# A change to a kernel

A Trainium2 kernel in raw Bass. Each change is traced through the code before it is run; then its result is given, and at the end why.

## The inputs

From the reference program:

~~~python
D_MODEL = 1024
BATCH = 1
SEQ = 512
DEPTH = 2
CHUNK = 64
QBLOCK = 128
HEAD_DIM = 64
EPS = 1e-6
H_FOX = 8
H_CHK = 8
N_LEFT_CHUNKS = 8
BAND = (N_LEFT_CHUNKS + 1) * CHUNK
REL_CLIP = 256
N_REL = CHUNK - 1 + REL_CLIP + 1
FORGET_BIAS = 3.0
H_SB = 8
H_MLA = 8
Q_LORA = 384
KV_LORA = 256
NOPE_DIM = 64
ROPE_DIM = 32
V_DIM = 64
ROPE_THETA = 10000.0
D_FF = 4 * D_MODEL
N_EVEN = (DEPTH + 1) // 2
N_ODD = DEPTH // 2
W_FOX = H_FOX * HEAD_DIM
W_CHK = H_CHK * HEAD_DIM
W_SB = H_SB * HEAD_DIM
W_MLA = H_MLA * V_DIM
SPLIT_AB = [W_FOX, W_FOX, W_FOX, H_FOX, W_CHK, W_CHK, W_CHK]
SPLIT_CD = [W_SB, W_SB, W_SB, Q_LORA, KV_LORA, ROPE_DIM]
IN_AB = sum(SPLIT_AB)
IN_CD = sum(SPLIT_CD)
MIX_AB = W_FOX + W_CHK
MIX_CD = W_SB + W_MLA
DEPTH_2 = 1
NORM_EPS = 1e-6
NEG_INF = -1e30
FORCE_SCORE = 1e9
DIFF_HEADS = 4
DIFF_VDIM = 2 * HEAD_DIM
DIFF_Q_BLOCK = 128
NSA_HEADS = 8
NSA_KV_GROUPS = 2
NSA_HPG = NSA_HEADS // NSA_KV_GROUPS
CMP_LEN = 32
CMP_STRIDE = 16
SEL_LEN = 64
WINDOW = 512
def setup_inputs(seed=0):
    out = dict(first_inputs(seed))
    for name, value in second_inputs(seed + 1).items():
        if name != "x":
            out[name + "_2"] = value
    return out
def setup_inputs(seed=0):
    import zlib
    import numpy as np
    out = dict(_drawn_inputs(seed))
    spreads = {}
    factors = {'rel_bias': 2.786,
     'q_norm': 8.0,
     'kv_norm': 5.384,
     'attn_norm_g_2': 4.949,
     'diff_subln_g_2': 7.46,
     'cmp_pe_k_2': 8.0,
     'cmp_pe_v_2': 3.51,
     'ffn_norm_g_2': 4.114,
     'final_norm_g_2': 2.808}
    for name, (base, spread) in spreads.items():
        noise = np.random.default_rng([zlib.crc32(name.encode()), seed]).standard_normal(out[name].shape)
        drawn = base * np.exp(spread * noise) if base else spread * noise
        out[name] = jnp.asarray(drawn.astype(out[name].dtype))
    for name, factor in factors.items():
        out[name] = (out[name] * factor).astype(out[name].dtype)
    return out
~~~

## The kernel

This version passes the check below. Parts that the changes do not touch are left out, as marked.

~~~python
from contextlib import ExitStack, contextmanager
import numpy as np
import concourse.bass as bass
from concourse import mybir
F32 = mybir.dt.float32
F32R = mybir.dt.float32r
I32 = mybir.dt.int32
ALU = mybir.AluOpType
ACT = mybir.ActivationFunctionType
X = mybir.AxisListType.X
P = 128
S = 512
D = 1024
KT = D // P
# ... lines 15 to 18 left out
EPS = 1e-6
# ... lines 20 to 23 left out
QK_SCALE = HEAD ** -0.5
# ... lines 25 to 39 left out
CONST_COLS = [("ident", 128), ("causal", 128), ("strict", 128), ("chunk", 128),
# ... lines 41 to 43 left out
    at, out = 0, {}
# ... lines 45 to 48 left out
PC, N_PARAM = columns(PARAM_COLS)
CO, N_CONST = columns(CONST_COLS)
class Count:
    def __init__(self):
        self.now, self.loops, self.skip = 0, [], 0
    def at(self, off=0, scale=1):
        value = self.now * scale + off
        for i, per in self.loops:
            value = i * (per * scale) + value
        return value
# ... lines 59 to 65 left out
def ring(tiles, slot):
    idle, banks = [2, slot, 1 - slot], {}
    for name, p, j, n in tiles:
        if j == 0:
            banks[name, p] = idle.pop(0)
        if j >= n - 1:
            last = banks[name, p]
# ... lines 73 to 83 stand in the diff
        with eng.Fori(0, times) as i:
            start = {name: self.named[name].now for name in per}
            before = {name: self.named[name].now for name in self.NAMES}
            for name, by in per.items():
                self.named[name].loops.append((i, by))
            yield i
            for name in self.NAMES:
# ... lines 91 to 94 left out
        for name, by in per.items():
            self.named[name].now = start[name] + times * by
AB_ITEMS = [(name, p, 8) for p in range(8) for name in "vqk"]
AB_AHEAD, AB_STEPS, HALF, TURN_AT = 30, 32, 3, 5
TABLES = {8: 0, 11: 1, 19: 2, 23: 3}
def units(items, low, high):
    at = 0
# ... lines 102 to 108 left out
def half(s, side):
    low = AB_AHEAD + (2 * s + side) * HALF
# ... lines 111 to 115 left out
    at, out = CD_AHEAD, {}
# ... lines 117 to 177 left out
def build(nc, slabs, x_in, params_in, consts_in, pos1_in, pos2_in, rel_in, lam_in, y_out):
    n_slabs = slabs.shape[0]
    rel_rows = nc.dram_tensor("rel_rows", (8, E_LEN), F32, kind="Internal").ap()
    with ExitStack() as stack:
        def sb(name, shape, dt=F32, scope=stack):
            return scope.enter_context(nc.sbuf_tensor(name, [P] + list(shape), dt))
        def sem(name):
            return stack.enter_context(nc.semaphore(name))
        G = stack.enter_context(nc.psum_tensor("gemm_banks", [P, 3, S], F32))
        SC = stack.enter_context(nc.psum_tensor("score_banks", [P, 4, S], F32))
        OB = stack.enter_context(nc.psum_tensor("out_bank", [P, S], F32))
# ... lines 189 to 194 left out
        consts, params = sb("consts", [N_CONST]), sb("params", [N_PARAM])
# ... lines 196 to 207 left out
        tmp = sb("tmp", [4, S])
        small = sb("small", [32])
# ... lines 210 to 213 left out
        rstd, rstd_in = sb("rstd", [S]), sb("rstd_in", [S])
        gain2 = sb("gain2", [KT])
        region = ExitStack()
        fox = sb("fox", [S], F32R, region)
        fox_of = sb("fox_of", [4, P], F32R, region)
        table, causal_ab = sb("table", [2, 2, S], F32, region), sb("causal_ab", [S], F32, region)
# ... lines 220 to 255 left out
        sq, acc, acc2 = sb("sq", [2, S], F32, region), sb("acc", [S], F32, region), sb("acc2", [S], F32, region)
# ... lines 257 to 263 left out
        region.close()
        hold = stack.enter_context(nc.sbuf_tensor("region_n", [P, 4 * S], F32))
        del hold
        ident, ones = consts[:, CO["ident"]], consts[:, CO["ones"]]
        x_landed = [sem(f"x_landed{j}") for j in range(KT)]
        small_landed, pos_landed, params_landed = sem("small_landed"), sem("pos_landed"), sem("params_landed")
        forget_split, forget_full, forget_in = sem("forget_split"), sem("forget_full"), sem("forget_in")
        neg_b_ready, fox_hi, eps_ready = sem("neg_b_ready"), sem("fox_hi"), sem("eps_ready")
        zeros_ready = sem("zeros_ready")
        rel_landed, rel_stored, t_landed = sem("rel_landed"), sem("rel_stored"), sem("t_landed")
        raw_landed = [sem("raw_landed0"), sem("raw_landed1")]
        slab_hi, slab_split = sem("slab_hi"), sem("slab_split")
# ... lines 276 to 282 stand in the diff
        t_ready, y_stored = sem("t_ready"), sem("y_stored")
        gained_out, y_ready = sem("gained_out"), sem("y_ready")
        angles_ready, sines_ready = sem("angles_ready"), sem("sines_ready")
        gates_soft, lam_in_ready, lam_exp = sem("gates_soft"), sem("lam_sums"), sem("lam_exp")
        h32_ready, w1_used, kr_ready = sem("h32_ready"), sem("w1_used"), sem("kr_ready")
        x2_ready, blk_ready, blk_hi_ready = sem("x2_ready"), sem("blk_ready"), sem("blk_hi_ready")
        logits_ready, pc_exp, pc_ready = sem("logits_ready"), sem("pc_exp"), sem("pc_ready")
        slab_used = sem("slab_used")
        halved, blk_lo_ready = sem("halved"), sem("blk_lo_ready")
        hid_exp, hid_ready, gate_exp = sem("hid_exp"), sem("hid_ready"), sem("gate_exp")
        sub_sq, sub_rstd, sub_scaled = sem("sub_sq"), sem("sub_rstd"), sem("sub_scaled")
        out_copied = sem("out_copied")
        scored, maxed, weighed = sem("scored"), sem("maxed"), sem("weighed")
        shared, evened, flipped = sem("shared"), sem("evened"), sem("flipped")
        taken, valued = sem("taken"), sem("valued")
        norm_full, mean_ready, gate_ready = sem("norm_full"), sem("mean_ready"), sem("gate_ready")
# ... lines 299 to 301 left out
        def _(sp):
# ... lines 303 to 305 left out
            sp.dma_start(consts[:, :], consts_in).then_inc(small_landed, 16)
# ... lines 307 to 323 left out
        def _(pool):
            with pool.Fori(0, n_slabs // 2) as i:
                for j in range(2):
                    for k in range(2):
                        part = slice(k * (SLAB // 2), (k + 1) * (SLAB // 2))
                        pool.wait_ge(slab_hi, i * 4 + (2 * j + k + 1))
                        pool.tensor_tensor(w_lo[:, j, part], raw[:, j, part], w_hi[:, j, part].bitcast(F32),
                                           ALU.subtract).then_inc(slab_split, 1)
            if n_slabs % 2:
                for k in range(2):
                    part = slice(k * (SLAB // 2), (k + 1) * (SLAB // 2))
                    pool.wait_ge(slab_hi, 2 * n_slabs + k - 1)
                    pool.tensor_tensor(w_lo[:, 0, part], raw[:, 0, part], w_hi[:, 0, part].bitcast(F32),
                                       ALU.subtract).then_inc(slab_split, 1)
        @block.tensor
        def _(pe):
# ... lines 340 to 365 left out
            def norm_sum(squares, sums=None, bank=1):
                c.acc.now += squares
                pe.wait_ge(acc_ready, c.acc.at())
                pe.matmul(OB[:, :] if bank else SC[:, 3, :], ones, (acc if sums is None else sums)[:, :], start=True,
                          stop=True).then_inc(norm_full, 1)
# ... lines 371 to 373 left out
            for kt in range(KT):
                pe.wait_ge(act_lo, c.lo.at(kt + 1))
# ... lines 376 to 388 left out
            pe.wait_ge(small_landed, 16)
# ... lines 390 to 407 left out
            def products(low, high):
                for name, p, j, n in units(AB_ITEMS, low, high):
                    at = ab_banks[name, p]
                    if name == "vt":
                        pe.wait_ge(gemm_free, done["v", p])
                        bank = open_ring(at)
                        for t in range(NB):
                            last = pe.transpose(bank[:, t * P:(t + 1) * P], VT[:, t * P:(t + 1) * P], ident)
                        close_ring(last, at, name, p)
                        continue
                    bank = open_ring(at) if j == 0 else G[:, at, :]
                    if j % 4 == 0:
                        pe.wait_ge(slab_split, c.slab.at(1 + j // 4, 2))
                    last = product(bank, j, P, h_hi[:, j, :], h_lo[:, j, :], j == 0, j == n - 1)
                    if j == n - 1:
                        close_ring(last, at, name, p)
                        c.slab.now += 1
            def block_of(s):
                return s // 4, s % 4, s % 2, (s % 4 + 1) * P
            def scores(s):
                p, i, b, w = block_of(s)
                if s >= 2:
                    pe.wait_ge(taken, s - 1)
                if i == 0:
# ... lines 432 to 438 stand in the diff
                        pe.matmul(SC[:, 2 * b + head, 0:w], fox_of[rows, p, :], fox[rows, 0:w],
                                  start=True, stop=False, skip_group_check=True)
                for head in range(2):
                    rows = slice(HEAD * head, HEAD * (head + 1))
                    pe.matmul(SC[:, 2 * b + head, 0:w], q_t[rows, p % 2, i * P:w], k_t[rows, p % 2, 0:w],
                              start=(p >= 4), stop=True, skip_group_check=True).then_inc(scored, 1)
            def flip(s):
                p, i, b, w = block_of(s)
                pe.wait_ge(evened, 2 * (s + 1))
                for head in range(2):
                    for j in range(i + 1):
                        last = pe.transpose(SC[:, 2 * b + head, j * P:(j + 1) * P],
                                            probs[:, b, head, j * P:(j + 1) * P], ident)
                last.then_inc(flipped, 1)
            def values(s):
                p, i, b, w = block_of(s)
                pe.wait_ge(taken, s + 1)
                if i == 0:
                    pe.wait_ge(gemm_free, done["vt", p])
                    if p >= 1:
                        pe.wait_ge(act_lo, c.lo.at(p))
                for j in range(i + 1):
                    for head in range(2):
                        chans = slice(HEAD * head, HEAD * (head + 1))
                        last = pe.matmul(OB[chans, i * P:w], V[:, p % 2, j, chans],
# ... lines 464 to 467 left out
            def early_out(n, low, high):
# ... lines 469 to 471 left out
                for kt in range(low, high):
                    if kt % 4 == 0:
                        pe.wait_ge(slab_split, c.slab.at(2 * n + 1 + kt // 4, 2))
                    pe.wait_ge(act_lo, c.lo.at(kt + 1))
# ... lines 476 to 486 left out
            def beside(s, side):
                if s in EARLY:
                    if s == min(EARLY) and side == 0:
                        c.gemm.settle(ab_after)
# ... lines 491 to 499 stand in the diff
                beside(s, 0)
                if s >= 1:
                    flip(s - 1)
                beside(s, 1)
# ... lines 504 to 508 left out
            c.lo.now += KT
            c.gemm.now += 2
            c.slab.now += 2
            def project_out(hi, lo, tiles=KT):
                for n in range(KT):
                    gemm_slab(hi, lo, tiles)
            def mlp():
# ... lines 516 to 525 left out
                with c.loop(pe, 3, slab=16, gemm=16, lo=8):
# ... lines 527 to 734 left out
            def e_half(h):
                for name, p, j, n in E_PLAN.get(h, ()):
                    if n == 1:
                        e_turn(name, p)
                    else:
                        e_tile(name, p, j, n)
# ... lines 741 to 813 left out
            for n in range(KT):
                gemm_slab(h_hi, h_lo)
                if n == 0:
                    pe.wait_ge(act_lo, c.lo.at(KT))
# ... lines 818 to 842 left out
            pe.wait_ge(acc_ready, c.acc.at(KT - 1))
            pe.matmul(OB[:, :], ones, acc[:, :], start=True, stop=False)
            pe.wait_ge(sq_ready, c.acc.at(KT))
            pe.matmul(OB[:, :], ones, sq[:, (c.acc.now + KT - 1) % 2, :], start=False, stop=True).then_inc(norm_full, 1)
        @block.scalar
        def _(act):
            c = Counts()
            def split(off=2):
# ... lines 851 to 855 left out
                for k in range(2):
                    part = slice(k * (SLAB // 2), (k + 1) * (SLAB // 2))
                    act.activation(w_hi[:, m % 2, part], raw[:, m % 2, part], ACT.Copy).then_inc(slab_hi, 1)
# ... lines 859 to 862 left out
            def link(ins):
                ins.then_inc(act_step, 1)
                c.link.now += 1
                act.wait_ge(act_step, c.link.at())
            def square(src, scale=1.0):
                if c.acc.past(1):
                    act.wait_ge(acc_ready, c.acc.at(-1))
# ... lines 870 to 878 stand in the diff
                act.activation(h_hi[:, j, :], x[:, j, :], ACT.Copy, scale=gains[:, j:j + 1]).then_inc(act_hi, 1)
                c.hi.now += 1
            def gains_of(name):
                return params[:, PC[name]]
            def round_norm(hi, tiles):
                for j in range(tiles):
                    act.wait_ge(h32_ready, c.h32.at(1))
                    act.activation(hi[:, j, :], tmp[:, j % 2, :], ACT.Copy).then_inc(act_hi, 1)
                    c.h32.now += 1
                    c.hi.now += 1
# ... lines 889 to 915 left out
            def products(low, high):
                for name, p, j, n in units(AB_ITEMS, low, high):
                    if name == "vt":
                        c.gemm.now += 1
                    elif j == n - 1:
                        c.gemm.now += 1
                        slab_done()
            def weigh(s, w):
# ... lines 924 to 927 left out
                for head in range(2):
                    act.activation(probs[:, b, head, 0:w], SC[:, 2 * b + head, 0:w], ACT.Exp,
                                   bias=top[:, b, head:head + 1], scale=-1.0,
                                   accum_out=mass[:, b, head:head + 1]).then_inc(weighed, 1)
            def even(s, w, need):
                b = s % 2
                act.wait_ge(shared, need)
                for head in range(2):
                    act.activation(probs[:, b, head, 0:w], probs[:, b, head, 0:w], ACT.Copy,
                                   scale=share[:, b, head:head + 1]).then_inc(evened, 1)
            def mixed(p):
                act.wait_ge(valued, 8 * (p + 1))
                act.activation(u_hi[:, p, :], OB[:, :], ACT.Copy).then_inc(act_hi, 1)
            def bias_table(s):
                if s in TABLES:
                    n = TABLES[s]
                    if n == 0:
                        act.wait_ge(rel_stored, 16)
                    if n >= 2:
                        act.wait_ge(maxed, 16 + 4 * (n - 1))
# ... lines 948 to 954 stand in the diff
            act.activation(tmp[0:8, 3, :], tmp[0:8, 2, :], ACT.Relu, bias=small[0:8, 4:5], scale=-1.0)
            link(act.activation(tmp[0:8, 1, :], tmp[0:8, 2, :], ACT.Abs, bias=params[0:8, PC["b_forget"]]))
            link(act.activation(tmp[0:8, 1, :], tmp[0:8, 1, :], ACT.Exp, scale=-1.0))
            act.activation(tmp[0:8, 1, :], tmp[0:8, 1, :], ACT.Ln, bias=ones[0:8, 0:1]).then_inc(gates_soft, 1)
# ... lines 959 to 964 stand in the diff
                    mixed((s - 5) // 4)
                if s < AB_STEPS:
                    weigh(s, (s % 4 + 1) * P)
                products(*half(s, 0))
# ... lines 969 to 971 left out
                products(*half(s, 1))
                if s == 1:
                    act.wait_ge(lam_in_ready, 1)
                    act.activation(small[:, 2:4], small[:, 0:2], ACT.Exp).then_inc(lam_exp, 1)
# ... lines 976 to 979 left out
            c.hi.now += KT
# ... lines 981 to 984 left out
            def rotary_table(j):
# ... lines 986 to 991 left out
                if j in (2, 5):
                    n = (2, 5).index(j)
                    link(act.activation(tmp[:, 3, :], tmp[:, 1, :], ACT.Abs))
                    act.activation((cos1, cos2)[n][:, :], tmp[:, 3, :], ACT.Sin, scale=-1.0,
                                   bias=consts[:, CO["half_pi"]]).then_inc(sines_ready, 1)
# ... lines 997 to 1002 left out
            def mlp(gains, more=None, beside=lambda j: None):
                def up(first):
                    for j in range(8):
# ... lines 1006 to 1009 left out
                        act.activation(u_hi[:, j, :], tmp[:, 2 + (c.gemm.now - 1) % 2, :],
                                       ACT.Copy).then_inc(act_hi, 1)
# ... lines 1012 to 1053 left out
            def soften(s):
# ... lines 1055 to 1062 left out
                if s >= 1:
                    before, w0 = (s - 1) % 2, ((s - 1) % 4 + 1) * P
                    act.wait_ge(maxed, AB_STEPS + s)
                    act.activation(probs[:, before, :, 0:w0], probs[:, before, :, 0:w0], ACT.Exp).then_inc(evened, 1)
                if s < STICK_STEPS:
                    act.activation(c_raw[:, 0:2, 0:w], z, ACT.Relu)
                    act.activation(part, part, ACT.Ln, bias=ones[:, 0:1]).then_inc(softened, 1)
            def cd_mixed(p):
                act.wait_ge(valued, 64 + 8 * (p + 1))
                act.activation(u_hi[:, p, :], OB[:, :], ACT.Copy).then_inc(act_hi, 1)
            marks["latent_act"] = marks["slabs_used"] = 0
            cd_products(0, 8)
            rsqrt(rstd_in)
            round_norm(cn_hi, Q_TILES)
            cd_products(8, 16)
            rsqrt(rstd_in)
# ... lines 1079 to 1088 left out
                if STICK_STEPS <= s < CD_STEPS:
                    even(s, (s % 4 + 1) * P, AB_STEPS + s - STICK_STEPS + 1)
                cd_products(*cd_half(s, 1))
            cd_mixed(7)
            c.hi.now += KT
# ... lines 1094 to 1106 stand in the diff
                    act.activation(x2[0:64, g, :], src[rows, :], ACT.Copy).then_inc(x2_ready, 1)
                    act.activation(x2[64:128, g, 0:S - 1], src[rows, 1:S], ACT.Copy).then_inc(x2_ready, 1)
            def blocks_high(kv):
                act.wait_ge(blk_ready, kv + 1)
                act.activation(blk_hi[:, :, :], blk[:, :, :], ACT.Copy).then_inc(blk_hi_ready, 1)
            def e_late(name, p):
# ... lines 1113 to 1118 left out
                elif name == "ns":
                    act.wait_ge(sub_scaled, p + 1)
                    act.activation(u_hi[:, p, :], sq_e[:, :], ACT.Copy).then_inc(act_hi, 1)
            def e_end(name, p):
                if name == "tk":
                    act.wait_ge(gemm_free, c.gemm.at())
                    act.activation(hidT[:, :, :], hx[:, :, :], ACT.Exp, scale=-1.0).then_inc(hid_exp, 1)
                elif name == "gt":
                    act.wait_ge(gemm_free, c.gemm.at())
                    act.activation(gates[:, :, :], gates[:, :, :], ACT.Exp, scale=-1.0).then_inc(gate_exp, 1)
                elif name == "cs":
                    act.wait_ge(logits_ready, p + 1)
                    act.activation(pc[:, :, :], sc_c[:, :, :], ACT.Exp).then_inc(pc_exp, 1)
                elif name == "ns":
                    act.wait_ge(gemm_free, c.gemm.at())
                    link(act.activation(rs[:, :], rs[:, :], ACT.Ln))
                    act.activation(rs[:, :], rs[:, :], ACT.Exp, scale=-0.5).then_inc(sub_rstd, 1)
# ... lines 1136 to 1147 left out
            def e_half(h):
                for name, p, turn in ends_of(h - 2):
                    if name == "kc":
                        blocks_high(0)
                for name, p, turn in ends_of(h - 1):
                    e_late(name, p)
                for name, p, j, n in E_PLAN.get(h, ()):
                    if name == "w1" and j % 4 == 3 and j < n - 1:
                        act.wait_ge(w1_used, 3 * p + j // 4 + 1)
                        split()
                        c.slab.now += 1
                    if j == n - 1:
                        if n == 1:
                            c.gemm.now += 1
                        elif name != "q" or p > 0:
                            gemm_slab()
                        taken_out[name, p] = c.gemm.at()
                        e_end(name, p)
                if h == 11:
                    blocks_high(1)
            def e_square(p):
# ... lines 1169 to 1171 left out
                act.activation(sq_e[:, :], OB[:, :], ACT.Square).then_inc(sub_sq, 1)
                act.activation(o_raw[:, :], OB[:, :], ACT.Copy).then_inc(out_copied, 1)
            def e_halve(s):
                b, w = s % 2, e_step(s)[3]
                act.wait_ge(shared, 48 + s + 1)
                act.activation(probs[:, b, 1, 0:w], probs[:, b, 1, 0:w], ACT.Copy, scale=share[:, b, 1:2]).then_inc(halved, 1)
# ... lines 1178 to 1212 left out
            def swiglu(tiles, first=False, finish=False):
# ... lines 1214 to 1228 left out
                for j in range(KT):
# ... lines 1230 to 1234 left out
                    if finish:
                        act.wait_ge(gemm_free, c.gemm.at())
                        square(x[:, j, :])
                        act.activation(g_b[:, j, :], x[:, j, :], ACT.Copy,
                                       scale=gains_of("final2")[:, j:j + 1]).then_inc(gained_out, 1)
# ... lines 1240 to 1252 left out
        def _(dve):
            c = Counts()
            def link(ins):
                ins.then_inc(dve_step, 1)
                c.link.now += 1
                dve.wait_ge(dve_step, c.link.at())
# ... lines 1259 to 1273 left out
            def wide_mask(tile, name):
                link(dve.memset(tile[:, 0:S - P], 0.0))
                link(dve.tensor_copy(tile[:, S - P:S], consts[:, CO[name]]))
# ... lines 1277 to 1297 left out
            def norm_tiles(src, gains, hi, lo, tiles):
                g = PC[gains].start
                normed(src[:, 0, :], params[:, g:g + 1], tmp[:, 0, :], rstd_in)
                for j in range(tiles):
                    if j + 1 < tiles:
                        normed(src[:, j + 1, :], params[:, g + j + 1:g + j + 2], tmp[:, (j + 1) % 2, :], rstd_in)
                    dve.wait_ge(act_hi, c.hi.at(1))
                    dve.tensor_tensor(lo[:, j, :], tmp[:, j % 2, :], hi[:, j, :].bitcast(F32),
                                      ALU.subtract).then_inc(act_lo, 1)
                    c.lo.now += 1
                    dve.wait_ge(act_lo, c.lo.at())
                    c.hi.now += 1
            def mean(width, tile, bank=1):
                dve.wait_ge(norm_full, c.norm.at(1))
                c.norm.now += 1
                dve.tensor_scalar(tile[:, :], OB[:, :] if bank else SC[:, 3, :], 1.0 / width, EPS, ALU.mult,
                                  ALU.add).then_inc(mean_ready, 1)
                dve.wait_ge(rstd_ready, c.rstd.at(1))
                c.rstd.now += 1
            def add_out(gains=None, beside=lambda j: None, more=False, squares=True, last_apart=False):
                for j in range(KT):
                    bank = result()
                    dve.tensor_tensor(x[:, j, :], bank, x[:, j, :], ALU.add).then_inc(gemm_free, 1)
# ... lines 1321 to 1353 left out
            link(dve.memset(small[:, :], 0.0))
            dve.memset(small[:, 5:6], EPS).then_inc(eps_ready, 1)
            dve.wait_ge(zeros_ready, 1)
            dve.tensor_scalar(fox[:, :], turned[:, 0, :], 1.0, None, ALU.mult)
            dve.wait_ge(params_landed, 16)
            dve.tensor_scalar(small[0:8, 4:5], params[0:8, PC["b_forget"]], -1.0, None, ALU.mult).then_inc(neg_b_ready, 1)
# ... lines 1360 to 1362 left out
            dve.tensor_tensor(wf[:, :, 32:40], forget, wf[:, :, 0:8].bitcast(F32), ALU.subtract).then_inc(forget_split, 1)
# ... lines 1364 to 1367 left out
            for j in range(1, KT):
                dve.wait_ge(sq_ready, j + 1)
                if j > 1:
                    dve.wait_ge(acc_ready, j)
                dve.tensor_tensor(acc[:, :], (acc if j > 1 else g_b[:, 0, :])[:, :], g_b[:, j, :],
                                  ALU.add).then_inc(acc_ready, 2 if j == 1 else 1)
            c.acc.now += KT
# ... lines 1375 to 1381 stand in the diff
                for name, p, j, n in units(AB_ITEMS, low, high):
                    if name != "vt" and j < n - 1:
                        continue
                    bank = G[:, ab_banks[name, p], :]
# ... lines 1386 to 1389 left out
                    elif name == "v":
                        last = dve.tensor_tensor(VT[:, :], bank, rstd[:, :], ALU.mult)
                    else:
                        k = "qk".index(name)
                        last = dve.scalar_tensor_tensor((q_t, k_t)[k][:, p % 2, :], bank, (QK_SCALE, 1.0)[k], rstd[:, :],
# ... lines 1395 to 1397 left out
            def maxima(s, w, masks):
                b = s % 2
                dve.wait_ge(scored, 2 * (s + 1))
                for head in range(2):
                    z = SC[:, 2 * b + head, 0:w]
                    last = dve.tensor_tensor_reduce(z, z, masks[head], -1.0, 3e38, ALU.add, ALU.min,
                                                    top[:, b, head:head + 1])
                last.then_inc(maxed, 1)
            def ab_masks(s):
                p, w = s // 4, (s % 4 + 1) * P
                if p < 4:
                    return [causal_ab[:, S - w:S]] * 2
# ... lines 1410 to 1412 left out
            def take(s):
# ... lines 1414 to 1417 left out
                dve.tensor_copy(turned[:, :, 0:w], SC[:, 2 * b:2 * b + 2, 0:w]).then_inc(taken, 1)
# ... lines 1419 to 1422 left out
            def mixed(p):
                dve.wait_ge(act_hi, c.hi.at(p + 1))
                dve.tensor_tensor(u_lo[:, p, :], OB[:, :], u_hi[:, p, :].bitcast(F32),
                                  ALU.subtract).then_inc(act_lo, 1)
            def bias_table(s):
                if s - 2 in TABLES:
                    n = TABLES[s - 2]
                    dve.wait_ge(t_landed, 16 * (n + 1))
                    dve.tensor_tensor(table[:, n % 2, :, 0:P], table[:, n % 2, :, 0:P],
                                      consts[:, CO["chunk"]][:, ::-1].unsqueeze(1).to_broadcast([P, 2, P]),
                                      ALU.add).then_inc(t_ready, 1)
# ... lines 1434 to 1453 stand in the diff
                prods = lam_parts[:, 256:384].rearrange("p (a d) -> p a d", a=2)
                link(dve.tensor_tensor(prods, parts[:, :, 0, :], parts[:, :, 1, :], ALU.mult))
                dve.tensor_reduce(small[:, 0:2], prods, X, ALU.add).then_inc(lam_in_ready, 1)
                dve.wait_ge(rel_landed, 16)
# ... lines 1458 to 1462 left out
            evacuated(3 * KT, AB_AHEAD)
            for s in range(AB_STEPS + 1):
# ... lines 1465 to 1477 left out
                if s == 2:
                    dve.wait_ge(lam_exp, 1)
                    dve.scalar_tensor_tensor(neg_lam[:, :], small[:, 3:4], -LAM_INIT, small[:, 2:3], ALU.add, ALU.subtract)
                    for name, tile in (("ident", ident_r), ("strict", strict_r)):
                        dve.tensor_scalar(tile[:, :], consts[:, CO[name]], 1.0, None, ALU.mult).then_inc(masks_ready, 1)
# ... lines 1483 to 1494 left out
            def split_u(j, s):
                dve.wait_ge(act_hi, c.hi.at(1))
                dve.tensor_tensor(u_lo[:, j, :], tmp[:, 2 + s, :], u_hi[:, j, :].bitcast(F32),
                                  ALU.subtract).then_inc(act_lo, 1)
                c.lo.now += 1
                dve.wait_ge(act_lo, c.lo.at())
# ... lines 1501 to 1568 left out
            def stick(s):
# ... lines 1570 to 1576 left out
                dve.tensor_tensor(probs[:, b, :, 0:w], z, soft[:, b, :, 0:w], ALU.subtract).then_inc(maxed, 1)
            def cd_take(s):
# ... lines 1579 to 1582 left out
                dve.tensor_copy(turned[:, :, 0:w], SC[:, 2 * b:2 * b + 2, 0:w]).then_inc(taken, 1)
# ... lines 1584 to 1587 left out
            def cd_mixed(p):
                dve.wait_ge(act_hi, c.hi.at(p + 1))
                dve.tensor_tensor(u_lo[:, p, :], OB[:, :], u_hi[:, p, :].bitcast(F32),
                                  ALU.subtract).then_inc(act_lo, 1)
# ... lines 1592 to 1624 left out
            c.hi.now += KT
            c.lo.now += KT
            c.gemm.settle(cd_after)
            add_out(gains_of("mlp1"))
            def second_block(j):
                if j == 1:
                    wide_mask(sin1, "causal")
                if j == 3:
# ... lines 1633 to 1645 stand in the diff
            link(dve.tensor_scalar(sub_g[:, :], params[:, PC["subln"]], 1.0 - LAM_INIT, None, ALU.mult))
            e_hi, e_lo = c.hi.now, c.lo.now
            window = bass.AP(x2[:, :, :].tensor, 0, [x2[:, :, :].ap[0], [2, CMP_M], [S, 2],
                                                     [CMP_STRIDE, CMP_BLOCKS]])
            def e_blocks(kv):
                dve.wait_ge(x2_ready, 4 * (kv + 1))
                dve.tensor_tensor(
                    blk[:, :, :].rearrange("p m (g c) -> p m g c", g=2), window,
                    params[:, PC[("pe_k", "pe_v")[kv]]].unsqueeze(2).unsqueeze(3).to_broadcast([P, CMP_M, 2, CMP_BLOCKS]),
                    ALU.add).then_inc(blk_ready, 1)
            def e_blocks_low(kv):
                dve.wait_ge(blk_hi_ready, kv + 1)
                dve.tensor_tensor(blk_lo[:, :, :], blk[:, :, :], blk_hi[:, :, :].bitcast(F32),
                                  ALU.subtract).then_inc(blk_lo_ready, 1)
            def e_third(name, p):
                if name == "kc":
                    e_blocks(0)
                elif name == "ns":
                    dve.wait_ge(act_hi, c.hi.at(p + 1))
                    dve.tensor_tensor(u_lo[:, p, :], sq_e[:, :], u_hi[:, p, :].bitcast(F32),
                                      ALU.subtract).then_inc(act_lo, 1)
# ... lines 1667 to 1669 left out
            def e_second(name, p):
                if name in ROTATED:
# ... lines 1672 to 1674 left out
                    dve.tensor_tensor(dst, dst, tmp[:, 2 + n % 2, :], ALU.add).then_inc(rope_ready, 1)
# ... lines 1676 to 1699 left out
            def e_first(name, p, turn):
# ... lines 1701 to 1711 left out
                if name in ROTATED:
                    scale = QK_SCALE if name in ("q", "nq") else 1.0
# ... lines 1714 to 1747 left out
                if name == "cs":
                    s4 = sc_c[:, :, :].rearrange("p i (h c) -> p i h c", h=2)
                    link(dve.tensor_reduce(tops[:, :, :], s4, X, ALU.max))
                    dve.tensor_tensor(s4, s4, tops[:, :, :].unsqueeze(3).to_broadcast([P, NB, 2, 32]),
                                      ALU.subtract).then_inc(logits_ready, 1)
            def e_half(h):
                for name, p, turn in ends_of(h - 3):
                    if name == "kc":
                        e_blocks_low(0)
                for name, p, turn in ends_of(h - 2):
                    e_third(name, p)
                for name, p, turn in ends_of(h - 1):
                    if name not in ROTATED:
                        e_second(name, p)
                for name, p, turn in ends_of(h):
                    e_first(name, p, turn)
                if h == 4:
                    e_blocks(1)
                    link(dve.memset(pcT[64:128, :, :], 0.0))
                if h == 12:
                    e_blocks_low(1)
            def e_take(s):
# ... lines 1770 to 1774 left out
                if br == 0:
                    last = dve.tensor_copy(turned[:, 0, 0:w], SC[:, 2 * b, 0:w])
                else:
                    last = dve.tensor_copy(turned[:, :, 0:w], SC[:, 2 * b:2 * b + 2, 0:w])
# ... lines 1779 to 1790 left out
            def e_combine(s):
                b, w = s % 2, e_step(s)[3]
                dve.wait_ge(halved, s + 1)
                dve.scalar_tensor_tensor(probs[:, b, 0, 0:w], probs[:, b, 0, 0:w], share[:, b, 0:1], probs[:, b, 1, 0:w],
                                         ALU.mult, ALU.add).then_inc(evened, 1)
            def e_mixed(p):
                dve.wait_ge(act_hi, c.hi.at(4 + p + 1))
                dve.tensor_tensor(u_lo[:, 4 + p, :], OB[:, :], u_hi[:, 4 + p, :].bitcast(F32),
                                  ALU.subtract).then_inc(act_lo, 1)
            def e_rotated(h):
                for name, p, turn in ends_of(h):
# ... lines 1802 to 1809 stand in the diff
                if s % 8 == 1 and s > DIFF_STEPS + 8:
                    e_mixed((s - DIFF_STEPS - 9) // 8)
                e_half(2 * s)
                if s >= 1:
# ... lines 1814 to 1817 left out
                e_half(2 * s + 1)
# ... lines 1819 to 1822 left out
            c.hi.now += KT
            c.lo.now += KT
            c.gemm.settle(e_after)
            for n in range(KT):
                dve.scalar_tensor_tensor(x[:, n, :], x[:, n, :], gains_of("final1")[:, n:n + 1], rstd_in[:, :],
                                         ALU.mult, ALU.mult)
                tokens(tmp[:, n % 2, :])
                c.gate.now += 2
                dve.wait_ge(gate_ready, c.gate.at())
# ... lines 1832 to 1835 left out
                link(dve.tensor_tensor(tmp[:, 2, :], tmp[:, 2, :], tmp[:, 3, :], ALU.add))
                link(dve.tensor_scalar(m_hi[:, n, :], tmp[:, 2, :], 1.0, None, ALU.mult))
                dve.tensor_tensor(m_lo[:, n, :], tmp[:, 2, :], m_hi[:, n, :].bitcast(F32),
                                  ALU.subtract).then_inc(act_lo, 1)
                c.lo.now += 1
                dve.wait_ge(act_lo, c.lo.at())
            add_out(gains_of("ffn2"))
            mean(D, rstd)
            def swiglu(tiles, finish=False):
                for j in range(tiles):
# ... lines 1846 to 1849 left out
                    dve.wait_ge(gate_ready, c.gate.at())
                    dve.tensor_tensor(tmp[:, 2 + s, :], tmp[:, 2 + s, :], tmp[:, s, :], ALU.mult).then_inc(h32_ready, 1)
                    c.h32.now += 1
                    dve.wait_ge(h32_ready, c.h32.at())
# ... lines 1854 to 1860 left out
            dve.wait_ge(rstd_ready, c.rstd.at(1))
            dve.wait_ge(gained_out, KT)
            for low, high in FINAL:
                dve.tensor_tensor(x[:, low:high, :], g_b[:, low:high, :],
                                  rstd[:, :].unsqueeze(1).to_broadcast([P, high - low, S]), ALU.mult).then_inc(y_ready, 1)
# ... lines 1866 to 1994 left out
~~~

## The check

Each version is built for the chip and then run in the instruction-level simulator with its race detector on. The run must end, and the outputs must be finite and agree with the reference within bounds. A version can fail by a data race, a semaphore race, a deadlock, NaN or inf, wrong values, a read of memory that it has not written, or a refusal by the build. The simulator fills memory that was never written with NaN and refuses most reads of bytes that still belong to an earlier tile.

## Change 1, to the kernel above

~~~diff
--- before.py
+++ after.py
@@ -73,11 +73,12 @@
             idle.append(last)
     return banks, 1 - last if last < 2 else slot
 class Counts:
-    NAMES = ("slab", "gemm", "step", "out", "hi", "lo", "h32", "acc", "rstd", "rope", "ln", "link", "norm", "gate")
+    NAMES = ("slab", "gemm", "step", "out", "hi", "lo", "h32", "acc", "rstd", "rope", "ln", "link", "norm", "gate",
+             "mean")
     def __init__(self):
         counts = [Count() for name in self.NAMES]
         (self.slab, self.gemm, self.step, self.out, self.hi, self.lo, self.h32, self.acc, self.rstd,
-         self.rope, self.ln, self.link, self.norm, self.gate) = counts
+         self.rope, self.ln, self.link, self.norm, self.gate, self.mean) = counts
         self.named = dict(zip(self.NAMES, counts))
     @contextmanager
     def loop(self, eng, times, **per):
@@ -276,7 +277,7 @@
         gemm_full, gemm_free = sem("gemm_full"), sem("gemm_free")
         act_hi, act_lo = sem("act_hi"), sem("act_lo")
         sq_ready, acc_ready, softened = sem("sq_ready"), sem("acc_ready"), sem("softened")
-        rstd_ready = sem("rstd_ready")
+        rstd_ready, squared_rstd = sem("rstd_ready"), sem("squared_rstd")
         swapped, rope_ready = sem("swapped"), sem("rope_ready")
         dve_step, act_step = sem("dve_step"), sem("act_step")
         rel_ready, masks_ready, fox_ready = sem("rel_ready"), sem("masks_ready"), sem("fox_ready")
@@ -432,7 +433,7 @@
                     pe.wait_ge(gemm_free, done["k", p])
                 if s == 0:
                     pe.wait_ge(fox_hi, 2)
-                    pe.wait_ge(fox_ready, 6)
+                    pe.wait_ge(fox_ready, 7)
                 if p < 4:
                     for head in range(2):
                         rows = slice(HEAD * head, HEAD * (head + 1))
@@ -491,9 +492,9 @@
                     early_out(*EARLY[s][side])
                 else:
                     products(*half(s, side))
-            products(KT, KT + 2)
+            products(KT, 2 * KT)
             norm_sum(KT, bank=0)
-            products(KT + 2, AB_AHEAD)
+            products(2 * KT, AB_AHEAD)
             for s in range(AB_STEPS + 1):
                 if s < AB_STEPS:
                     scores(s)
@@ -870,9 +871,16 @@
                 act.activation(sq[:, c.acc.slot, :], src, ACT.Square, scale=scale).then_inc(sq_ready, 1)
                 c.acc.now += 1
             def rsqrt(tile):
-                act.wait_ge(mean_ready, c.norm.at(1))
+                act.wait_ge(mean_ready, c.mean.at(1))
+                c.mean.now += 1
                 c.norm.now += 1
                 link(act.activation(tile[:, :], tile[:, :], ACT.Ln))
+                act.activation(tile[:, :], tile[:, :], ACT.Exp, scale=-0.5).then_inc(rstd_ready, 1)
+                c.rstd.now += 1
+            def rsqrt_of(bank, tile):
+                act.wait_ge(norm_full, c.norm.at(1))
+                c.norm.now += 1
+                link(act.activation(tile[:, :], bank, ACT.Ln, bias=small[:, 5:6], scale=1.0 / D))
                 act.activation(tile[:, :], tile[:, :], ACT.Exp, scale=-0.5).then_inc(rstd_ready, 1)
                 c.rstd.now += 1
             def gained(j, gains):
@@ -948,7 +956,8 @@
                     act.dma_start(table[:, n % 2, :, :], bass.AP(rel_rows.tensor, n * (2 * E_LEN) + 1,
                                                                 [[1, P], [E_LEN, 2], [1, S]])).then_inc(t_landed, 16)
             products(0, KT)
-            rsqrt(rstd)
+            act.wait_ge(eps_ready, 1)
+            rsqrt_of(SC[:, 3, :], rstd)
             act.wait_ge(small_landed, 16)
             act.wait_ge(forget_in, 1)
             act.wait_ge(neg_b_ready, 1)
@@ -959,6 +968,8 @@
             products(KT, 2 * KT)
             act.wait_ge(fox_ready, 5)
             act.activation(fox[64:72, :], tmp[0:8, 2, :], ACT.Copy).then_inc(fox_hi, 1)
+            act.wait_ge(fox_ready, 7)
+            act.activation(fox[96:104, :], fox[32:40, :].bitcast(F32), ACT.Copy).then_inc(fox_hi, 1)
             products(2 * KT, AB_AHEAD)
             for s in range(AB_STEPS + 1):
                 if s % 4 == 1 and s >= 5:
@@ -1094,13 +1105,18 @@
             project_out(gains_of("mlp1"))
             mlp(gain2, gains_of("final1"))
             gemm_slab()
-            act.wait_ge(mean_ready, c.norm.at(1))
+            act.wait_ge(norm_full, c.norm.at(1))
             c.norm.now += 1
-            link(act.activation(rstd_in[:, :], rstd_in[:, :], ACT.Ln))
-            link(act.activation(tmp[:, 2, :], rstd_in[:, :], ACT.Exp, scale=-1.0))
+            link(act.activation(rstd_in[:, :], OB[:, :], ACT.Ln, bias=small[:, 5:6], scale=1.0 / D))
+            act.activation(tmp[:, 2, :], rstd_in[:, :], ACT.Exp, scale=-1.0).then_inc(squared_rstd, 1)
             act.activation(rstd_in[:, :], rstd_in[:, :], ACT.Exp, scale=-0.5).then_inc(rstd_ready, 1)
             c.rstd.now += 1
-            rsqrt(rstd)
+            act.wait_ge(mean_ready, c.mean.at(1))
+            c.mean.now += 1
+            c.norm.now += 1
+            link(act.activation(rstd[:, :], rstd[:, :], ACT.Ln, bias=small[:, 5:6], scale=1.0 / D))
+            act.activation(rstd[:, :], rstd[:, :], ACT.Exp, scale=-0.5).then_inc(rstd_ready, 1)
+            c.rstd.now += 1
             def windows(src, kv):
                 for g in range(2):
                     rows = slice(64 * g, 64 * g + 64)
@@ -1375,7 +1391,15 @@
             dve.wait_ge(forget_full, 1)
             link(dve.tensor_copy(tmp[0:8, 3, :], OB[32:40, :]))
             link(dve.tensor_tensor(tmp[0:8, 2, :], tmp[0:8, 3, :], OB[0:8, :], ALU.add))
-            mean(D, rstd, 0)
+            dve.wait_ge(small_landed, 16)
+            oh = CO["onehot"].start
+            for p in range(4):
+                dve.tensor_scalar(fox_of[:, p, :], ones, consts[:, oh + p:oh + p + 1], None,
+                                  ALU.mult).then_inc(fox_ready, 1)
+            wide_mask(causal_ab, "causal")
+            dve.wait_ge(rstd_ready, c.rstd.at(1))
+            c.rstd.now += 1
+            c.norm.now += 1
             ab_banks, ab_after = ring(units(AB_ITEMS, KT, 8 * len(AB_ITEMS)), 1 - c.gemm.slot)
             ab_banks["v", 0] = c.gemm.slot
             def evacuated(low, high):
@@ -1434,20 +1458,13 @@
             dve.tensor_tensor(tmp[0:8, 2, :], tmp[0:8, 2, :], rstd[0:8, :], ALU.mult).then_inc(forget_in, 1)
             evacuated(0, KT)
             evacuated(KT, 2 * KT)
-            dve.wait_ge(small_landed, 16)
-            oh = CO["onehot"].start
-            for p in range(4):
-                dve.tensor_scalar(fox_of[:, p, :], ones, consts[:, oh + p:oh + p + 1], None,
-                                  ALU.mult).then_inc(fox_ready, 1)
-            wide_mask(causal_ab, "causal")
             dve.wait_ge(gates_soft, 1)
             dve.tensor_tensor_scan(tmp[0:8, 2, :], tmp[0:8, 1, :], tmp[0:8, 3, :], 0.0, ALU.add, ALU.add).then_inc(fox_ready, 1)
             dve.wait_ge(fox_ready, 5)
-            dve.tensor_scalar(fox[0:8, :], tmp[0:8, 2, :], 1.0, None, ALU.mult).then_inc(fox_hi, 1)
+            dve.tensor_scalar(fox[0:8, :], tmp[0:8, 2, :], 1.0, None, ALU.mult).then_inc(fox_ready, 1)
+            dve.wait_ge(fox_ready, 6)
+            dve.tensor_tensor(fox[32:40, :], tmp[0:8, 2, :], fox[0:8, :].bitcast(F32), ALU.subtract).then_inc(fox_ready, 1)
             evacuated(2 * KT, 3 * KT)
-            dve.wait_ge(fox_hi, 2)
-            dve.tensor_tensor(fox[32:40, :], tmp[0:8, 2, :], fox[0:8, :].bitcast(F32), ALU.subtract)
-            dve.tensor_tensor(fox[96:104, :], tmp[0:8, 2, :], fox[0:8, :].bitcast(F32), ALU.subtract).then_inc(fox_ready, 1)
             def tables_begun():
                 parts = lam_parts[:, 0:256].rearrange("p (a b d) -> p a b d", a=2, b=2)
                 dve.wait_ge(pos_landed, 48)
@@ -1633,13 +1650,12 @@
                     dve.memset(kcmp[:, :], 0.0)
                     link(dve.memset(V_cmp[:, :], 0.0))
             mlp(gain2, more=True, beside=second_block)
-            mean(D, rstd_in)
-            dve.wait_ge(norm_full, c.norm.at(1))
-            c.norm.now += 1
-            link(dve.scalar_tensor_tensor(rstd[:, :], SC[:, 3, :], 1.0 / D, tmp[:, 2, :], ALU.mult, ALU.mult))
-            dve.tensor_scalar(rstd[:, :], rstd[:, :], EPS, None, ALU.add).then_inc(mean_ready, 1)
-            dve.wait_ge(rstd_ready, c.rstd.at(1))
-            c.rstd.now += 1
+            dve.wait_ge(norm_full, c.norm.at(2))
+            dve.wait_ge(squared_rstd, 1)
+            dve.tensor_tensor(rstd[:, :], SC[:, 3, :], tmp[:, 2, :], ALU.mult).then_inc(mean_ready, 1)
+            c.norm.now += 2
+            dve.wait_ge(rstd_ready, c.rstd.at(2))
+            c.rstd.now += 2
             link(dve.tensor_tensor(rstd[:, :], rstd[:, :], rstd_in[:, :], ALU.mult))
             for table2 in (cos2, sin2):
                 link(dve.tensor_tensor(table2[:, :], table2[:, :], rstd[:, :], ALU.mult))
@@ -1802,8 +1818,8 @@
                     if name in ROTATED:
                         e_second(name, p)
             for h in range(-E_AHEAD, 0):
+                e_half(h)
                 e_rotated(h - 1)
-                e_half(h)
             for s in range(E_STEPS + 1):
                 if s < E_STEPS:
                     maxima(E_BASE + s, e_step(s)[3], [sin1[:, S - e_step(s)[3]:S]] * 2)
~~~

### Trace

**1. Hunks in order.**
- `NAMES`: adds a `mean` counter.
- Semaphores: adds `squared_rstd`.
- PE `scores`: `fox_ready` 6 becomes 7.
- PE: the first `norm_sum(KT, bank=0)` moves from after unit KT+2 to after 2*KT (bank SC 3).
- ACT: `rsqrt` waits `mean_ready` by `c.mean`; new `rsqrt_of` reads PSUM.
- ACT: the first norm waits `eps_ready`, then `rsqrt_of(SC[:, 3, :], rstd)`.
- ACT: writes `fox[96:104]` after `fox_ready` 7.
- ACT, second block: reads OB, writes `tmp[:, 2]`, `rstd_in`, `rstd`.
- DVE: `mean` removed from the first norm; `fox_of` and `causal_ab` are built earlier.
- DVE: low half of `fox` moved before `evacuated(2 * KT, 3 * KT)`.
- DVE, second block: one product in place of `mean` and two operations.
- DVE: `e_half(h)` and `e_rotated(h - 1)` swapped.

**2. Counters.** `NAMES` has 15 names, the list comprehension makes 15 counts, and the unpacking has 15 targets. `norm` counts `norm_full` on ACT and DVE. On ACT `rsqrt_of` adds 1 to `norm` only, while `rsqrt` adds 1 to both. DVE adds 1 to `norm` by hand after the first `rstd_ready` wait, and 2 in the second block. `mean_ready` now misses the first norm and one increment of the second block; ACT's `c.mean` skips the same two. The first later `rsqrt` therefore waits `mean_ready` >= 1, which the first later `mean` supplies. The sequences agree.

**3. `fox_ready`.** All increments are on DVE: four `fox_of` give 4, the scan 5, `fox[0:8]` 6, `fox[32:40]` 7. The scan is ordered before its reader by `wait_ge(fox_ready, 5)`, and `fox[0:8]` before the subtraction by `wait_ge(fox_ready, 6)`. ACT's copy of `tmp[0:8, 2]` waits 5; its copy of `fox[32:40]` waits 7. PE waits 7, and `fox_hi` 2, which now comes from ACT alone. Every writer of the four row groups is covered, and no count has two sources. The subtraction's two SBUF inputs both start at partition 0, so the quadrant hazard does not arise.

**4. Can ACT wait for 7 without a cycle?** ACT issues `gates_soft`, then `products(KT, 2 * KT)`, then the waits. DVE reaches 7 after `evacuated(KT, 2 * KT)` and `gates_soft`. Neither needs ACT work printed after the wait. No cycle here.

**5. First norm through ACT.** PE writes SC bank 3 and increments `norm_full`; `rsqrt_of` waits it. Ln has `scale=1.0 / D` and `bias=small[:, 5:6]`. That column is written by `dve.memset(small[:, 5:6], EPS).then_inc(eps_ready, 1)`, and ACT waits `eps_ready`. The result is ln(sum/D + EPS), then exp(-0.5 ln), as before. The Trainium skill's page on ScalarE gives func(scale*in+bias), and the PSUM page allows ScalarE reads of PSUM. Both operands are legal.

Could PE overwrite bank 3 during that read? `scores(1)` writes 2*1+1 = 3 without a `taken` wait, but follows `scores(0)`, which waits `gemm_free` for `done["k", 0]`. DVE evacuates k only after `rstd_ready`. The read has ended by then.

**6. Moved norm on PE: a deadlock?** v is units 0..7, q 8..15, k 16..23. Before `norm_full`, PE now finishes q. Its q bank is `idle[0]` = 2, while `ab_banks["v", 0] = c.gemm.slot` is 0 or 1, so q needs no v evacuation for a bank. q uses slab 1; ACT's `split(off=2)` runs two ahead, so slab 1 belongs to the initial splits, though those lines are left out.

The sharper question is `vt`: `pe.wait_ge(gemm_free, done["v", p])`. DVE evacuates v only after `rstd_ready`, which needs `norm_full`. If `vt` of p = 0 were emitted among units 8..15, PE would wait before its own norm matmul, a cycle; emitted among 16..23 it is harmless. `TURN_AT` is 5, but the body of `units` that places it is left out. The printed lines show no such emission in q, so this remains the main open risk, not a finding.

**7. Earlier DVE writes.** `fox_of` and `causal_ab` are now written before PE has necessarily read `acc`. Each has its own `sb` name in the region. Regions are reused, and the layout lines between are left out; no printed line puts `acc` under `fox_of` or `causal_ab`. The operand `consts` is covered by the moved `small_landed` wait, and `wide_mask` links its own writes. `tmp[0:8, 2]` and `tmp[0:8, 3]` are not touched by the moved block. The multiplication by `rstd` still follows `rstd_ready`.

**8. Second block.** PE does one norm into OB, then one into SC 3. ACT waits the first `norm_full`, reads OB and writes ln into `rstd_in`; `link` orders the two Exps. `tmp[:, 2]` increments `squared_rstd`. The in-place Exp of `rstd_in` follows the Exp that reads it in program order, with no wait between the two. DVE waits two `norm_full` and `squared_rstd`, then writes SC3*tmp into `rstd`. ACT applies 1/D and EPS inside Ln: the old expression, regrouped. DVE waits `rstd_ready` by 2 before reading both tiles.

Do ACT's writes of `tmp[:, 2]` and `rstd_in` race with DVE's MLP? `norm_full` follows `acc_ready` from the end of DVE's `mlp`, with the printed DVE uses of `tmp` and `rstd_in` before it. Ordered.

**9. OB afterwards.** Later PE writes of OB come from attention values, behind projections whose evacuation needs the new `rstd`. ACT's OB read finished before `rstd_ready`. SC 3 was read by DVE before `mean_ready`. Both banks are free.

**10. Swapped E prologue.** For h from -E_AHEAD to -1, `e_half(h)` now precedes the rotation's second part for h-1. `e_second` uses `tmp[:, 2 + n % 2, :]`, two slots, so one newer item can be in flight beside the older one. Rotations keep their order: the last prologue trip handles h = -2. How n is counted is in left-out lines; no printed line makes the swap wrong.

**11. Forecast.** No printed line closes a failure. The riskiest new access is ACT's read of SC bank 3; the `norm_full` wait closes it ahead, and `pe.wait_ge(gemm_free, done["k", p])` behind. The chief doubt is a deadlock if `vt` of p = 0 falls inside q, then the rotation swap. A pass is the likelier result, with modest confidence.

Verdict before the run: it passes the check (chance of passing: 57 in 100).

### Result

The version passed the check. It also gave the right result on a Trainium2 chip.

## Why change 1 passed

A near version failed with a semaphore race:

~~~text
SemaphoreRace: DVE (I-12439) waits for semaphore $115 fox_hi >= 1, which can be met by DVE (I-12437) (incremented it to 1) and also by Activation (I-9443) (incremented it to 2): on hardware the wait may pass after either.
~~~

From that version to this one (the hunks that bear on the fault; 3 others are left out):

~~~diff
--- before.py
+++ after.py
@@ -270,5 +271,4 @@
         forget_split, forget_full, forget_in = sem("forget_split"), sem("forget_full"), sem("forget_in")
         neg_b_ready, fox_hi, eps_ready = sem("neg_b_ready"), sem("fox_hi"), sem("eps_ready")
-        fox_lo = sem("fox_lo")
         zeros_ready = sem("zeros_ready")
         rel_landed, rel_stored, t_landed = sem("rel_landed"), sem("rel_stored"), sem("t_landed")
@@ -434,5 +434,5 @@
                 if s == 0:
                     pe.wait_ge(fox_hi, 2)
-                    pe.wait_ge(fox_lo, 2)
+                    pe.wait_ge(fox_ready, 7)
                 if p < 4:
                     for head in range(2):
@@ -968,6 +969,6 @@
             act.wait_ge(fox_ready, 5)
             act.activation(fox[64:72, :], tmp[0:8, 2, :], ACT.Copy).then_inc(fox_hi, 1)
-            act.wait_ge(fox_lo, 1)
-            act.activation(fox[96:104, :], fox[32:40, :].bitcast(F32), ACT.Copy).then_inc(fox_lo, 1)
+            act.wait_ge(fox_ready, 7)
+            act.activation(fox[96:104, :], fox[32:40, :].bitcast(F32), ACT.Copy).then_inc(fox_hi, 1)
             products(2 * KT, AB_AHEAD)
             for s in range(AB_STEPS + 1):
@@ -1460,7 +1462,7 @@
             dve.tensor_tensor_scan(tmp[0:8, 2, :], tmp[0:8, 1, :], tmp[0:8, 3, :], 0.0, ALU.add, ALU.add).then_inc(fox_ready, 1)
             dve.wait_ge(fox_ready, 5)
-            dve.tensor_scalar(fox[0:8, :], tmp[0:8, 2, :], 1.0, None, ALU.mult).then_inc(fox_hi, 1)
-            dve.wait_ge(fox_hi, 1)
-            dve.tensor_tensor(fox[32:40, :], tmp[0:8, 2, :], fox[0:8, :].bitcast(F32), ALU.subtract).then_inc(fox_lo, 1)
+            dve.tensor_scalar(fox[0:8, :], tmp[0:8, 2, :], 1.0, None, ALU.mult).then_inc(fox_ready, 1)
+            dve.wait_ge(fox_ready, 6)
+            dve.tensor_tensor(fox[32:40, :], tmp[0:8, 2, :], fox[0:8, :].bitcast(F32), ALU.subtract).then_inc(fox_ready, 1)
             evacuated(2 * KT, 3 * KT)
             def tables_begun():
~~~

The easiest place to break was the split of the forget sums into `fox`: two engines fill four row groups, and DVE must read `fox[0:8, :]` back right after writing it.

In the near version that write ended in `.then_inc(fox_hi, 1)` and DVE then ran `dve.wait_ge(fox_hi, 1)`. ACT's copy into `fox[64:72, :]` also increments `fox_hi`, released by the same `fox_ready` 5, and nothing orders the two. The message names exactly this: the wait of DVE (I-12439) can be met by DVE (I-12437) or by Activation (I-9443). Met by ACT alone, the subtraction could read `fox[0:8, :]` before it is written.

The passing version moves the write onto `fox_ready`. Its printed increments are all on DVE: four `fox_of` writes, the scan 5, `fox[0:8]` 6, `fox[32:40]` 7. `dve.wait_ge(fox_ready, 5)` and `dve.wait_ge(fox_ready, 6)` put 5, 6 and 7 in sequence, so `dve.wait_ge(fox_ready, 6)` can be met by one write only.

`fox_hi` now has two increments, both ACT's, and its one printed wait is PE's `pe.wait_ge(fox_hi, 2)`, which needs both. ACT's second copy waits for 7, so `fox[32:40]` is complete. The rule, from the message, is that a wait must not be open to different increments that nothing orders.

The trace in hindsight. Step 3 decided it: it recounted `fox_ready` to 7, found every printed increment on DVE and `fox_hi` fed by ACT alone, which is what the near version lacked. It did not single this out as the riskiest place; step 11 chose the read of SC bank 3.

The pass settles the deadlock doubt of step 6 (the `vt` turn before the moved norm) and the rotation swap of step 10. Steps 6, 7 and 10 rested on left-out lines; so did step 8, for PE's two norms and the end of the MLP. Step 8 also had only program order for the in-place Exp.

To carry over. When a change makes an engine wait on a semaphore for its own write, list every increment of that semaphore on every engine: if another engine's unordered increment can also reach the count, the wait does not prove the write.
